# A change to a kernel

A Trainium2 kernel in raw Bass. Each change is traced through the code before it is run; then its result is given, and at the end why.

## The inputs

From the reference program:

~~~python
D_MODEL = 1024
BATCH = 1
SEQ = 256
DEPTH = 1
GRID_W = 64
CTX_LEN = 256
N_HEADS = 4
D_KEY = D_MODEL // 2
D_VAL = D_MODEL
HEAD_K = D_KEY // N_HEADS
HEAD_V = D_VAL // N_HEADS
DECAY_RANK = 16
DECAY_TAU = 16.0
CHUNK = 64
D_CONV = D_MODEL
CONV_W = 3
D_FF = ((-(-8 * D_MODEL // 3)) + 255) // 256 * 256
EPS = 1e-6
IN_SPLITS = (D_KEY, D_KEY, D_VAL, D_VAL, 2 * DECAY_RANK, D_CONV, D_CONV, D_CONV, D_MODEL, D_MODEL)
N_IN = sum(IN_SPLITS)
Q_BLOCK = 128
D_FF_2 = 2816
FFN_RES_WEIGHT = 0.5
ADA_SUBLAYERS = 3
ADA_WIDTH = ADA_SUBLAYERS * 3 * D_MODEL
MLA_HEADS = 8
MLA_Q_RANK = 256
MLA_KV_RANK = 128
MLA_NOPE = 64
MLA_ROPE = 32
MLA_V = 64
ROPE_THETA = 10000.0
CA_HEADS = 8
CA_HEAD_DIM = 64
CA_LEFT_CHUNKS = 8
CA_BAND = CA_LEFT_CHUNKS + 1
MAX_REL_DIST = 256
CA_WIDTH = CA_HEADS * CA_HEAD_DIM
MLA_OUT_WIDTH = MLA_HEADS * MLA_V
W_IN_COLS = MLA_Q_RANK + MLA_KV_RANK + MLA_ROPE + 3 * CA_WIDTH + 2 * D_MODEL
NEG_INF = -1e30
_drawn_inputs = setup_inputs
def setup_inputs(seed=0):
    out = dict(first_inputs(seed))
    for name, value in second_inputs(seed + 1).items():
        if name != "x":
            out[name + "_2"] = value
    return out
def setup_inputs(seed=0):
    import zlib
    import numpy as np
    out = dict(_drawn_inputs(seed))
    spreads = {}
    factors = {'ctx': 2.909,
     'c_ctx': 4.092,
     'b_ada': 4.261,
     'g_mix': 6.292,
     'w_dec_up': 3.168,
     'b_dec': 38.377,
     'g_head': 64.0,
     'g_ffn': 29.118,
     'g_final': 2.794,
     'mla_q_norm_2': 8.0,
     'mla_kv_norm_2': 3.252,
     'rel_bias_2': 4.617,
     'ffn2_norm_2': 3.999}
    for name, (base, spread) in spreads.items():
        noise = np.random.default_rng([zlib.crc32(name.encode()), seed]).standard_normal(out[name].shape)
        drawn = base * np.exp(spread * noise) if base else spread * noise
        out[name] = __import__('jax').numpy.asarray(drawn.astype(out[name].dtype))
    for name, factor in factors.items():
        out[name] = (out[name] * factor).astype(out[name].dtype)
    return out
~~~

## The kernel

This version passes the check below. Parts that the changes do not touch are left out, as marked.

~~~python
import math
from contextlib import ExitStack
import concourse.bass as bass
from concourse import mybir
F32 = mybir.dt.float32
F32R = mybir.dt.float32r
U32 = mybir.dt.uint32
I32 = mybir.dt.int32
ALU = mybir.AluOpType
ACT = mybir.ActivationFunctionType
AX = mybir.AxisListType
P = 128
D = 1024
T = 256
TT = T // P
KD = D // P
EPS = 1e-6
H1, HK, HV = 4, 128, 256
RANK = 16
CH = 64
NC = T // CH
DFF = 2816
NF = DFF // 256
H2 = 8
NOPE, ROPE, VD = 64, 32, 64
HR = ROPE // 2
QH = NOPE + ROPE
NEG = -1e30
# ... lines 29 to 35 stand in the diff
P1 = ([("dd", 0)] + [("k", n) for n in range(2)] + [("v", n) for n in range(4)] + [("q", n) for n in range(2)]
      + [(s, n) for n in range(4) for s in ("cb", "cc", "ch")] + [("g", n) for n in range(4)]
      + [("conv_out", n) for n in range(4)] + [(s, n) for s in ("ga", "gb") for n in range(4)]
      + [("gla_out", n) for n in range(4)] + [("mix_out", n) for n in range(4)])
P2 = ([("ql", 0), ("kl", 0), ("cq", 0), ("cq", 1), ("uq", 0), ("ck", 0), ("ck", 1), ("ukv", 0), ("cv", 0), ("cv", 1)]
      + [(s, n) for s in ("ga2", "gb2") for n in range(4)]
      + [("bra", n) for n in range(2)] + [("brb", n) for n in range(2)] + [("out2", n) for n in range(4)])
N1, N2, NFF = len(P1), len(P2), 3 * NF
BASE_FFN = [N1, N1 + NFF, N1 + 2 * NFF + N2]
BASE_P2 = N1 + 2 * NFF
UNITS = N1 + 3 * NFF + N2
DUAL = ("dd", "k", "v")
U_K, U_V, U_Q, U_CB = (P1.index((s, 0)) for s in ("k", "v", "q", "cb"))
TOKEN_MAJOR = ("v", "g", "mix_out", "ql", "kl", "cv", "out2")
def unit_banks(base, plan):
    banks, held, before = [], {}, []
    for n, (kind, m) in enumerate(plan):
        if n == 0:
            b = [0]
        elif kind in DUAL:
            b = [4, 7] if n % 2 == 0 else [5, 6]
        elif kind in ("uq", "ukv"):
            b = [0, 1, 2, 3]
        elif kind in ("bra", "brb"):
            b = [4, 5] if m % 2 == 0 else [6, 7]
        else:
            b = [4 + n % 2]
        before.append(sorted({held[x] for x in b if x in held}))
        for x in b:
            held[x] = n
        banks.append(b)
    return banks, before
BANKS1, BEFORE1 = unit_banks(0, P1)
BANKS2, BEFORE2 = unit_banks(0, P2)
DVE_EVACS = ("ch", "g", "gla_out", "mix_out", "bra", "brb", "out2")
def evac_counts(plan, start_act, start_dve):
    a, v, out = start_act, start_dve, []
    for kind, _ in plan:
        if kind in DVE_EVACS:
            v += 1
            out.append(("dve", v))
        else:
            a += 1
            out.append(("act", a))
    return out, a, v
EV1, A1, V1 = evac_counts(P1, 0, 0)
EV2, _, _ = evac_counts(P2, A1, V1)
JOBS = []
for _kind in ("mla", "ca"):
    JOBS += [(_kind, 0, (0, 2, 4, 6)), (_kind, 0, (1, 3, 5, 7))]
    JOBS += [(_kind, 1, hs) for hs in ((0, 2), (1, 3), (4, 6), (5, 7))]
NJ = len(JOBS)
ADA = []
for _blk, _col in ((0, 2), (0, 3), (0, 4), (0, 5),
                   (1, 0), (1, 1), (1, 2), (1, 3), (1, 4),
                   (1, 5), (1, 6), (1, 7),
                   (1, 8)):
    ADA += [(_blk, _col * D + 256 * n) for n in range(4)]
NADA1, NADAF, NADA2 = 16, 10, 12
ADA_P2 = NADA1 + 2 * NADAF
ADA_LAST = ADA_P2 + NADA2
MOD_STEP = {4: 0, 5: 1, 7: 2, 9: 3, 11: 4, 13: 5, 16: 6, 18: 7, 21: 8, 24: 9, 26: 10, 28: 11, 30: 12, 32: 13, 34: 14, 36: 15}
ADA_FFN = [n for n in range(len(ADA)) if NADA1 <= n < ADA_P2 or n >= ADA_LAST]
ADA_MIX = [n for n in range(len(ADA)) if n not in ADA_FFN]
LAST_STEPS = (0, NF - 4, NF - 3, NF - 2)
def ada_pos(n):
    return n if n < NADA1 else n - NADA1 if n < ADA_P2 else n - ADA_P2
GATE_UNITS = [0, 12, 24, 36, 48]
NORM_UNITS = {2: (4, 8), 3: (16, 20), 4: (28, 32), 5: (40, 44)}
VEC = {"g_mix": 0, "g_ffn": 8, "ffn1_norm_2": 16, "mix_norm_2": 24, "ffn2_norm_2": 32,
       "b_dec": 40, "w_conv": 48, "mla_q_norm_2": 72, "mla_kv_norm_2": 74}
NVEC = 75
PARTIAL = {2: 0, 5: 2}
BROWS = 48 + 72
ADA2_STEP = [1, 3, 5, 7, 9, 11, 12, 13, 14, 15, 16, 17]
def build(nc, a, out):
    with ExitStack() as ctx:
        def sb(name, shape, dt=F32):
            return ctx.enter_context(nc.sbuf_tensor(name, shape, dt))
        def sem(name):
# ... lines 116 to 127 left out
        ones = sb("ones", [P, P])
        twin = [ctx.enter_context(nc.psum_tensor(f"twin{i}", [P, 2, 512], F32)) for i in range(4)]
        bank = [twin[i // 2][:, i % 2, :] for i in range(8)]
# ... lines 131 to 165 left out
        acc = at(0, 20 * UC)
# ... lines 167 to 250 left out
        unit_used = sem("unit_used")
# ... lines 252 to 254 left out
        dve_chain = sem("dve_chain")
# ... lines 256 to 535 left out
        def norm_bank(n, b):
            return {0: (1, 2, 1, 2), 1: (4, 7, 4, 7), 2: (5, 6, 7, 2), 5: (4, 6, 7, 2)}.get(n, (4, 5, 6, 2))[b]
        def column_bank(n):
            return 7 if n in (3, 4) else 3
        def gate_bank(r):
            return {0: 6, 3: 2}.get(r, 4)
# ... lines 542 to 547 left out
        def head_group(n2, half):
            return {6: half, 7: 2 + half, 8: 4 + half, 9: 6 + half}.get(n2)
# ... lines 550 to 572 left out
        def _(pool):
# ... lines 574 to 644 left out
            nc.gpsimd.memset(ones[:], 1.0)
# ... lines 646 to 1029 left out
            run(bcol, bank[6][:, P:P + BROWS]).then_inc(vec_done, 1)
            squares(0)
            squares(1)
            start_quarter(0)
            split(1, count=2)
            start_quarter(1)
            start_quarter(2)
            start_quarter(3)
            split(2)
            for u in range(N1):
                if u and u not in (U_V, U_V + 1):
                    evac1(u - 1)
                if u:
                    split(u + 2)
                gla_front(u)
                gla_step(2 * (u - 1 - U_Q) + 1)
                if P1[u - 1][0] == "ch":
                    conv_tap(P1[u - 1][1])
                if P1[u - 2][0] == "ch":
                    conv_high(P1[u - 2][1])
                gla_step(2 * (u - U_Q))
                if u == U_CB + 7:
                    head_squares()
            partial_squares(2)
            evac1(N1 - 1)
            squares(2)
            modulate(2)
            ffn(0)
            piece_squares(0)
            modulate(3)
            ffn(1)
            piece_squares(1)
            modulate(4)
            second()
            squares(5)
            modulate(5)
            ffn(2)
            piece_squares(2)
            for t in range(TT):
                act.wait_ge(frs_done, 2 + t + 1)
                act.wait_ge(xg_piece, 4 + t + 1)
                run(XN[:, t, 512:D], xg[:, t, 512:D], scale=rstd[:, 14 + t:15 + t]).then_inc(out_act, 1)
        @block.tensor
        def _(pe):
            def mm(o, l, r, start, stop, **kw):
                return nc.tensor.matmul(o, l, r, start=start, stop=stop, **kw)
            def three(o, w, x, stat_w, first, last, **kw):
                (wh, wl), (xh, xl) = w, x
                for j, (p, q) in enumerate(((wh, xh), (wh, xl), (wl, xh))):
                    l, r = (p, q) if stat_w else (q, p)
                    ins = mm(o, l, r, first and j == 0, last and j == 2, **kw)
                return ins
            def step_product(u, o, x, half, token_major, k, start, w0=None, check=True):
                s = ring(u)
                wh = whi[s][:].rearrange("p (k w) -> p k w", k=KD)
                wl = wlo[s][:].rearrange("p (k w) -> p k w", k=KD)
                ms = slice(P * half, P * half + P)
                if token_major:
                    w, xx = (wh[:, k, :], wl[:, k, :]), (x[0][:, k, ms], x[1][:, k, ms])
                else:
                    ws = ms if w0 is None else slice(w0, w0 + P)
                    w, xx = (wh[:, k, ws], wl[:, k, ws]), (x[0][:, k, :], x[1][:, k, :])
                return three(o, w, xx, not token_major, start, k == KD - 1, skip_group_check=not check)
            def product(u, o, x, half, token_major, w0=None):
                for k in range(KD):
                    ins = step_product(u, o, x, half, token_major, k, k == 0, w0)
                return ins
            def first_product(u, o, x, halves, token_major, low, before, w0=None):
                each = 1 if low is hlo_done else 2
                for b in range(KD // each):
                    pe.wait_ge(low, before + b + 1)
                    for half in range(halves):
                        for k in range(each * b, each * b + each):
                            ins = step_product(u, o[:, T * half:T * half + T], x, half, token_major, k,
                                               k == 0 and half == 0, w0, False)
                return ins
            A, B = (A_hi, A_lo), (B_hi, B_lo)
            def keep_warm(b, count):
                for _ in range(count):
                    mm(bank[b][:, 0:P], ones[:], ones[:], True, True)
# ... lines 1110 to 1116 stand in the diff
                        for kk in range(2):
                            k = 2 * b + kk
                            c = T * kk + P * t
                            ins = nc.tensor.transpose(bank[norm_bank(n, b)][:, c:c + P], src[:, t, P * k:P * k + P],
# ... lines 1121 to 1127 stand in the diff
                pe.wait_ge(gr_in, 16 * (r + 1))
                for x in range(2):
                    c = UC * ada_pos(g0) + 512 * x
                    ins = mm(bank[gate_bank(r) + x][:], ones[:], acc[:, c:c + 512], True, True)
                ins.then_inc(gr_mm, 1)
            def shift_and_scale(n, b):
                pe.wait_ge(*ada_done(NORM_UNITS[n][1] + 3))
                for x in range(2):
# ... lines 1136 to 1142 stand in the diff
                    eng, count = ev[v]
                    pe.wait_ge(evac_sem[eng], count)
            def decay_products(g0):
                if g0 == 0:
                    pe.wait_ge(dec_in, 128)
                    pe.wait_ge(consts, 1)
                    pe.wait_ge(act_evac, EV1[0][1])
                else:
                    pe.wait_ge(z_min, 2 * g0)
                for g in (g0, g0 + 1):
                    d, p, order = gla_pass(g)
                    for h in range(2):
                        for i in range(4):
                            r, c = slice(32 * i, 32 * i + 32), HK * (2 * p + h)
                            o = T * (g % 2) + P * h
                            ins = mm(bank[i][:, o:o + P], wdec[r, d, c:c + HK], dd_out[r, :], True, True)
                ins.then_inc(zd_mm, 4)
            def turn_keys(g, src, done):
                src = pair3(src)
                for t in range(TT):
                    for h in range(2):
                        c = P * (2 * t + h)
                        ins = nc.tensor.transpose(bank[g][:, c:c + P], src[:, h, P * t:P * t + P], ident)
                ins.then_inc(done, 1)
            def ctx_state(g):
                d, p, order = gla_pass(g)
                pe.wait_ge(ktc_sb, g + 1)
                if g >= 2:
                    pe.wait_ge(s0_ready, g - 1)
                for h in range(2):
                    c = HV * (2 * p + h)
                    for t in range(TT):
                        ins = mm(bank[6 + g % 2][:, HV * h:HV * h + HV], k_tokc[g][:, t, h, :], v_c[:, t, c:c + HV],
                                 t == 0, t == TT - 1)
                ins.then_inc(s0_mm, 1)
            def chunk_state(g, n):
                d, p, order = gla_pass(g)
                c = order[n]
                t, off = c // 2, CH * (c % 2)
                rows = slice(off, off + CH)
                pe.wait_ge(kt_sb, g + 1)
                if n:
                    pe.wait_ge(v_add, kv_order(g, n - 1))
                elif g < 2:
                    pe.wait_ge(s0_ready, g + 3)
                else:
                    pe.wait_ge(sc_ready, g - 1)
                for h in range(2):
                    v0 = HV * (2 * p + h)
                    ins = mm(bank[6 + g % 2][:, HV * h:HV * h + HV], k_tok[g][rows, t, h, :],
                             v_l[rows, t, v0:v0 + HV], True, True)
                ins.then_inc(kv_mm, 1)
            def scores(g):
                d, p, order = gla_pass(g)
                q3, k3 = pair3(Qb[g]), pair3(Lb[g])
                pe.wait_ge(qm_done, q_order(g))
                pe.wait_ge(v_add, kv_order(g, 2))
                for h in range(2):
                    for c in range(NC):
                        for x in range(2):
                            js = CH * c + CH // 2 * x
                            i0, ni = (CH * c, CH) if x == d else (js, CH // 2)
                            r0, c0 = js % P, P * (2 * (c // 2) + h) + i0 % P
                            ins = mm(bank[6 + g % 2][r0:r0 + CH // 2, c0:c0 + ni], k3[:, h, js:js + CH // 2],
                                     q3[:, h, i0:i0 + ni], True, True)
                ins.then_inc(sc_mm, 1)
            def inside_chunks(g):
                d, p, order = gla_pass(g)
                pe.wait_ge(sc_ready, g + 1)
                for t in range(TT):
                    for h in range(2):
                        c = HV * (2 * p + h)
                        mm(bank[2 * t + p][:, HV * h:HV * h + HV], scT[g % 2][:, t, h, :], v_l[:, t, c:c + HV],
                           d == 0 and h == 0, False, skip_group_check=True)
            def between_chunks(g):
                d, p, order = gla_pass(g)
                q3 = pair3(Qb[g])
                pe.wait_ge(s_scaled, kv_order(g, 2))
                for t in range(TT):
                    for h in range(2):
                        for c in (2 * t, 2 * t + 1):
                            S = state(g, order.index(c))
                            off = CH * (c % 2)
                            ins = mm(bank[2 * t + p][off:off + CH, HV * h:HV * h + HV],
# ... lines 1227 to 1269 left out
            def ffn(f):
                u0, n0 = BASE_FFN[f], NF * f
                def up_step(u, b, half, k):
# ... lines 1273 to 1278 left out
                    if k:
                        mm(o[:, 0:T], wl, A_hi[:, k, :], False, False, skip_group_check=True)
                        return mm(o[:], wh, pair, False, k == KD - 1, skip_group_check=True)
                    mm(o[:], wh, pair, True, False, skip_group_check=True)
                    return mm(o[:, 0:T], wl, A_hi[:, k, :], False, False, skip_group_check=True)
# ... lines 1284 to 1328 left out
            def second():
                def job(slot):
                    if slot < NJ:
# ... lines 1332 to 1335 left out
                        for x, h in enumerate(heads):
# ... lines 1337 to 1341 left out
                            ins = mm(bank[score_bank(slot)][:, K * x:K * x + K], l, r, True, True)
# ... lines 1343 to 1351 left out
                    if 3 <= slot < NJ + 3:
# ... lines 1353 to 1357 left out
                        for x, h in enumerate(heads):
                            for kt in range(t + 1):
                                c = P * (x * (t + 1) + kt)
                                ins = mm(o[:, VD * h:VD * h + VD], pT[j % 2][:, c:c + P], v[:, kt, VD * h:VD * h + VD],
# ... lines 1362 to 1476 left out
            def start_modulation(q):
# ... lines 1478 to 1481 left out
                for k in range(KD):
                    for i in range(4):
                        x, m = divmod(i, 2)
                        ins = mm(bank[3][32 * i:32 * i + 32, 0:P], c_wide[:, k, :],
# ... lines 1486 to 1504 left out
            def decay_quarter(q):
# ... lines 1506 to 1510 left out
                for m in range(2):
                    k = 2 * q + m
                    for i in range(4):
                        x, th = 1 - i // 2, i % 2
                        ins = mm(bank[0][32 * i:32 * i + 32, 0:P], dd_w[:, k, 0:2 * RANK],
# ... lines 1516 to 1573 left out
                for half in range(2):
                    o = bank[1][:, 0:T] if half and (kind, n) == ("mix_out", 3) else \
                        bank[b[0]][:, T * half:T * half + T]
                    ins = product(u, o, x, half, kind in TOKEN_MAJOR)
                    if kind in DUAL:
                        ins = product(u, bank[b[1]][:, T * half:T * half + T], B, half, kind in TOKEN_MAJOR)
                    if half:
                        ins.then_inc(unit_used, 1)
                    elif (kind, n) == ("mix_out", 3):
                        ins.then_inc(half_out, 1)
                    gla(u, half)
                if kind == "ga":
                    pe.wait_ge(gt_done, n + 1)
                    if n >= 2:
                        pe.wait_ge(onlo_done, n - 1)
                    for m in range(2):
                        for t in range(TT):
                            c = T * m + P * t
                            f0 = HV * n + P * m
                            ins = nc.tensor.transpose(bank[6 + n % 2][:, c:c + P], on[:, t, f0:f0 + P], ident)
                    ins.then_inc(ont_tr, 1)
            norm(2)
            ffn(0)
            norm(3)
            ffn(1)
            norm(4)
            second()
            norm(5)
            ffn(2)
        @block.vector
        def _(dve):
            n_chain = [0]
            def link(ins):
                n_chain[0] += 1
                ins.then_inc(dve_chain, 1)
                dve.wait_ge(dve_chain, n_chain[0])
            def tt(o, x, y, op):
                return nc.vector.tensor_tensor(o, x, y, op)
            def ts(o, x, s1, s2, op0, op1=ALU.bypass):
                if s2 is None:
                    return nc.vector.tensor_scalar(o, x, s1, None, op0)
                return nc.vector.tensor_scalar(o, x, s1, s2, op0, op1)
            def stt(o, x, sc, y, op0, op1):
                return nc.vector.scalar_tensor_tensor(out=o, in0=x, scalar=sc, in1=y, op0=op0, op1=op1)
            def rest(o, x, hi):
                return tt(o, x, hi.bitcast(F32), ALU.subtract)
            def split(u, i=0, count=1):
                if isinstance(i, int) and u + 3 * i >= UNITS:
                    return
                dve.wait_ge(hi_ready, lin(3, i, u + 1))
                rest(wlo[ring(u)][:], raw[ring(u)][:], whi[ring(u)][:]).then_inc(lo_ready, count)
            def split_part(u, part):
                dve.wait_ge(hi_ready, u + 1)
                cs = slice(0, 3 * UC) if part == 0 else slice(3 * UC, KD * UC)
                ins = rest(wlo[ring(u)][:, cs], raw[ring(u)][:, cs], whi[ring(u)][:, cs])
                if part:
                    ins.then_inc(lo_ready, 1)
            def adapt(n, i, dst, blk):
                s = 0 if blk == 0 else 2
                arrived, count = ada_landing(n)
                dve.wait_ge(arrived, lin(16, i, count))
                for k in range(KD):
                    if k:
                        dve.wait_ge(ada_mac, lin(KD, i, KD * ada_order(n) + k))
                        ins = stt(dst, ada_raw[:, k, :], c3[:, k, s:s + 1], dst, ALU.mult, ALU.add)
                    else:
                        ins = ts(dst, ada_raw[:, k, :], c3[:, k, s:s + 1], None, ALU.mult)
                    ins.then_inc(ada_mac, 1)
            def adapt_half(n):
                m, h = n - n % 2, n % 2
                dst = acc[:, UC * ada_pos(m):UC * ada_pos(m) + 2 * UC]
                dve.wait_ge(*ada_landing(n))
                for k in range(4):
                    c = c3[:, 4 * h + k, 2:3]
                    if h or k:
                        dve.wait_ge(ada_mac, KD * ada_order(n) + 2 * k)
                        ins = stt(dst, ada_half[:, k, :], c, dst, ALU.mult, ALU.add)
                    else:
                        ins = ts(dst, ada_half[:, k, :], c, None, ALU.mult)
                    ins.then_inc(ada_mac, 2)
# ... lines 1654 to 1660 stand in the diff
                    ins = stt(scale[:, s, :], scale[:, s, :], 1.0, vec[:, gain:gain + KD], ALU.add, ALU.mult)
                ins.then_inc(as_done, 1)
            def gate_row(r):
                dve.wait_ge(gr_mm, r + 1)
                for x in range(2):
                    g = GR[:, 512 * x:512 * x + 512]
                    ins = tt(g, g, bank[gate_bank(r) + x][:], ALU.add)
                ins.then_inc(gr_done, 1)
            def norm(n):
                src, dst = (ctxX if n == 0 else xg if n == 3 else X), norm_source(n)
                for t in range(TT):
                    c = 2 * n + t
                    dve.wait_ge(rstd_done, c + 1)
                    ts(dst[:, t, :], src[:, t, :], rstd[:, c:c + 1], None, ALU.mult).then_inc(xn_done, 1)
            def start_copy(q):
                dve.wait_ge(start_mm, q + 1)
                nc.vector.tensor_copy(start_rows[q], bank[3][:, 0:P]).then_inc(start_row, 1)
            def start_columns(q):
                k = slice(2 * q, 2 * q + 2)
                v = bank[3][:, T:T + P].rearrange("p (x k s) -> p x s k", x=2, k=2)[:, :, 0:2, :]
                both = [P, 2, 2]
                if q:
                    start_copy(q)
                dve.wait_ge(start_cols, q + 1)
                if q == 0:
                    dve.wait_ge(vec_done, 1)
                tt(shift[:, :, k], v[:, 0], bcol[:, 2 * q:2 * q + 2].unsqueeze(1).to_broadcast(both), ALU.add)
                c = KD + 2 * q
                link(tt(scale[:, :, k], v[:, 1], bcol[:, c:c + 2].unsqueeze(1).to_broadcast(both), ALU.add))
                g = VEC["g_mix"] + 2 * q
                stt(scale[:, :, k], scale[:, :, k], 1.0, vec[:, g:g + 2].unsqueeze(1).to_broadcast(both),
                    ALU.add, ALU.mult).then_inc(start_mod, 1)
            def start_quarter(q):
                ks = slice(2 * q, 2 * q + 2)
                start_columns(q)
                dve.wait_ge(start_mod, q + 1)
                dve.wait_ge(tr_done, start_turned(1, q))
                for m in range(2):
                    k = 2 * q + m
                    ins = ts(start_h[0][q][:, m, :], bank[norm_bank(1, q)][:, T * m:T * m + T],
                             scale[:, 0, k:k + 1], shift[:, 0, k:k + 1], ALU.mult, ALU.add)
                ins.then_inc(h_dve, 1)
                for s, (hi, lo) in ((1, (B_hi, B_lo)), (0, (A_hi, A_lo))):
                    dve.wait_ge(hhi_done, 2 * q + (1 if s else 2))
                    rest(lo[:, ks, :], start_h[s][q], hi[:, ks, :]).then_inc(hlo_done, 2)
            def affine(n, k):
                return ts(HF[:, k, :], bank[norm_bank(n, k // 2)][:, k % 2 * T:k % 2 * T + T],
                          scale[:, 0, k:k + 1], shift[:, 0, k:k + 1], ALU.mult, ALU.add)
            def norm_low(n):
                h, (hi, lo) = HF, norm_dest(n)
                def own(k):
                    dve.wait_ge(tr_done, 4 * n + k // 2 + 1)
                    affine(n, k).then_inc(h_dve, 1)
                def low(k):
                    dve.wait_ge(hhi_done, norm_count(n, k))
                    if k % 4 >= 2:
                        dve.wait_ge(h_dve, h_count(n, k))
                    rest(lo[:, k, :], h[:, k, :], hi[:, k, :]).then_inc(hlo_done, 1)
                dve.wait_ge(as_done, n - 1)
                own(2)
                low(0)
                own(3)
                low(1)
                low(2)
                own(6)
                low(3)
                own(7)
                for k in range(4, KD):
                    low(k)
            def conv(n):
                def tap(j, m):
                    c = VEC["w_conv"] + KD * j + 2 * n + m
                    return vec[:, c:c + 1]
                u4 = uS.rearrange("p (m r t) -> p m r t", m=2, t=CH)
                y4 = yS.rearrange("p (m r t) -> p m r t", m=2, t=CH)
                dve.wait_ge(tap_done, n + 1)
                for m in range(2):
                    y = y4[:, m, :, 1:CH]
                    ins = stt(y, u4[:, m, :, 0:CH - 1], tap(0, m), y, ALU.mult, ALU.add)
                link(ins)
# ... lines 1741 to 1833 left out
            def sums(g):
# ... lines 1835 to 1906 left out
            def gla_front(u):
                if u == U_K:
                    log_decays(0)
                    sums(0)
                    sums(1)
                if u == U_K + 1:
                    log_decays(2)
                    sums(2)
                    split(U_V + 2)
                    sums(3)
# ... lines 1917 to 1942 left out
            def ffn(f):
# ... lines 1944 to 1959 left out
                def step(i, m):
# ... lines 1961 to 1964 left out
                    if f < 2:
                        n1 = NADA1 + NADAF * f
                        if isinstance(i, int):
                            dst = acc[:, UC * (NADAF * f + i):UC * (NADAF * f + i) + UC]
                        else:
                            dst = acc[:, bass.ds(lin(UC, i, UC * NADAF * f), UC)]
                        adapt(n1, i, dst, ADA[n1 + m][0])
                    elif m in LAST_STEPS and i == m:
                        n1 = ADA_LAST + LAST_STEPS.index(m)
                        adapt(n1, 0, acc[:, UC * ada_pos(n1):UC * ada_pos(n1) + UC], ADA[n1][0])
# ... lines 1975 to 2175 left out
            for u in range(N1):
# ... lines 2177 to 2191 left out
                if u in MOD_STEP:
                    n = MOD_STEP[u]
                    adapt(n, 0, acc[:, UC * ada_pos(n):UC * ada_pos(n) + UC], ADA[n][0])
# ... lines 2195 to 2249 left out
~~~

## The check

Each version is built for the chip and then run in the instruction-level simulator with its race detector on. The run must end, and the outputs must be finite and agree with the reference within bounds. A version can fail by a data race, a semaphore race, a deadlock, NaN or inf, wrong values, a read of memory that it has not written, or a refusal by the build. The simulator fills memory that was never written with NaN and refuses most reads of bytes that still belong to an earlier tile. The race detector takes semaphore waits and drains, with what follows from them, as order. Queue order serves between TensorE's matmuls and transposes, except in the row-tile case below; on another engine it does not order a compute instruction's write after an earlier compute instruction's read, whatever the distance. It also counts as data races, when nothing orders them, two engines on one PSUM bank and 32-partition quadrant, reads included; two matmuls from different row tiles of one tiling mode into one bank and quadrant; and two Pool instructions in which different Q7 cores both read or both write the same 16 partitions, the cores being counted from each operand's start partition. A wait on an engine's compute instruction covers its earlier compute instructions. Most reads of SBUF or PSUM bytes last written under another tensor's name are refused, padding included.

## Change 1, to the kernel above

~~~diff
--- before.py
+++ after.py
@@ -29,7 +29,7 @@
 QR, KVR = 256, 128
 UC = 256
 RING = 3
-KW = 32
+KW = 24
 Q0, K0, V0, G0, DD0 = 0, 512, 1024, 2048, 3072
 CB0, CC0, CHH0, GA0, GB0 = 3104, 4128, 5152, 6176, 7200
 QL0, KL0, CQ0, CK0, CV0, SA0, SB0 = 0, 256, 416, 928, 1440, 1952, 2976
@@ -1110,7 +1110,10 @@
             def norm(n):
                 src = norm_source(n)
                 shift_and_scale(n, column_bank(n))
+                warm = {2: 4, 5: 5}.get(n, 3)
                 for t in range(TT):
+                    if n == 3:
+                        keep_warm(warm, 4 if t else 6)
                     for b in range(4):
                         if b == 0:
                             pe.wait_ge(xn_done, 2 * n + t + 1)
@@ -1121,7 +1124,7 @@
                                                       ident)
                         if t == TT - 1:
                             ins.then_inc(tr_done, 1)
-                keep_warm({2: 4, 5: 5}.get(n, 3), 3)
+                keep_warm(warm, 3)
             def gate(r):
                 g0 = GATE_UNITS[r]
                 pe.wait_ge(*ada_done(g0 + 3))
@@ -1136,7 +1139,7 @@
                     for k in range(KD):
                         c = UC * ada_pos(NORM_UNITS[n][x]) + P * k
                         o = KW * (KD * x + k)
-                        ins = mm(bank[b][:, o:o + KW], acc[:, c:c + P], ones[:, 0:KW], True, True)
+                        ins = mm(bank[b][:, o:o + P], acc[:, c:c + P], ones[:], True, True)
                 ins.then_inc(as_mm, 1)
             def wait_banks(u, before, ev):
                 for v in before:
@@ -1654,7 +1657,7 @@
             def columns(n, b, gain, bias0, src):
                 dve.wait_ge(as_mm, n - 1)
                 for s in src:
-                    sums = bank[b][:].rearrange("p (k w) -> p k w", w=KW)[:, :, 0]
+                    sums = bank[b][:, 0:2 * KD * KW].rearrange("p (k w) -> p k w", w=KW)[:, :, 0]
                     sh, sc = sums[:, 0:KD], sums[:, KD:2 * KD]
                     tt(shift[:, s, :], sh, bcol[:, bias0:bias0 + KD], ALU.add)
                     link(tt(scale[:, s, :], sc, bcol[:, bias0 + KD:bias0 + 2 * KD], ALU.add))
~~~

### Trace

1. Hunks in order.
 - `KW` goes from 32 to 24, which changes the column stride in the shift/scale sums.
 - `norm(n)` on TensorE names `warm`. For n == 3 it adds `keep_warm(warm, 6)` before t = 0 and `keep_warm(warm, 4)` before t = 1, both into bank 3.
 - The trailing `keep_warm` now takes `warm`, with the same values as before.
 - `shift_and_scale` now writes `o:o + P` with all of `ones`, in bank 7 for n = 3, 4 and bank 3 otherwise.
 - `columns` on VectorE reads `bank[b][:, 0:2 * KD * KW]` at stride 24.

2. Do the wider writes fit one bank? o = 24·(8x+k). First trip (x=0, k=0): 0:128. Middle (x=1, k=0): 192:320. Last (x=1, k=7): 360:488. The limit is 512 fp32 columns, so all sixteen stay inside.

3. Does a wide write destroy a column that is read later? The reader wants columns 0, 24, ..., 360. Product j writes 24j to 24j+127, and product j+1 starts at 24j+24, so no later product touches column 24j. Earlier products put their own sums there, and product j overwrites them with start=True. The Trainium skill's PSUM page says that a `first_mm` matmul overwrites, and its TensorE page that matmuls complete in program order. Each column read therefore ends with its own unit's sum.

4. Is the reader's shape right? 2·8·24 = 384 = 16 groups of 24, and `[:, :, 0]` gives sixteen columns. `sums[:, 0:KD]` and `sums[:, KD:2 * KD]` are shift and scale as before. `as_mm` is still raised by the last product and awaited by `dve.wait_ge(as_mm, n - 1)`. All columns up to 383 are written. `ones` is [128, 128], filled by the Pool memset, and `keep_warm` already uses it whole, so the operand is legal. Other uses of KW, if any, stand in omitted lines.

5. Is the refactored trailing call unchanged? n=2 gives bank 4, n=5 bank 5, the others bank 3. It still follows all transposes and hence both `xn_done` waits.

6. Who owns bank 3 at the first added call? For n = 3 the TensorE order is: `ffn(0)`, then `shift_and_scale(3, 7)`, then `keep_warm(3, 6)`, and only then `pe.wait_ge(xn_done, 2 * n + t + 1)`, which is 7. The added writes to bank[3][:, 0:128] are thus issued straight after ffn(0)'s products and the sixteen sums.

7. What does ffn(0) leave in PSUM? Its down product is T × D = 256 × 1024 fp32, which over 128 partitions is 2048 columns, or four banks. It accumulates over the 11 trips while the up products use full 512-column outputs for (hi, lo) pairs. The printed maps point to the location. After an FFN the sums go to bank 7 instead of 3, transposes start in 4, 5, 6, and bank 2 is used only at b = 3, after `xn_done`. `column_bank` avoids 3 exactly for n = 3, 4, where it would be written before any wait on the FFN output's reader. That fits the output lying in banks 0 to 3. The assignment itself is in omitted lines, so this is inference.

8. Does a wait before the added call cover the reads of bank 3? The only printed wait in `shift_and_scale` is `ada_done(NORM_UNITS[3][1] + 3)`, which is unit 23. Units 16 to 25 are adapted one per FFN trip, so unit 23 belongs to trip 7 of 0..10. It finishes before the down product is even complete and says nothing of its evacuation. `xn_done` 7 would likely cover it: VectorE raises it on a compute instruction of `norm(3)`, which stands behind all of its own `ffn(0)`. That wait stands behind the new call.

9. What follows in bank 3? TensorE runs six matmuls with start=True into columns 0:128 while the FFN result there still awaits the reader. The write and that read are unordered, and both touch one bank in every quadrant. At t = 1, `keep_warm(3, 4)` sits after the wait for 7. If all reads precede the first normalised tile, that one is ordered. The t = 0 call has no such cover.

10. Could value damage show first? Overwritten sums would corrupt `xg`, but the race detector reports the unordered pair itself. No wait forms a new cycle and no semaphore count changes, so deadlock and semaphore race stay unlikely. The stride change holds on all sixteen columns. The deciding fault is the early warm-up write into bank 3 against the evacuation of ffn(0)'s output. The forecast is a data race, with doubt left only by the omitted FFN tail.

Verdict before the run: it fails with a data race (chance of passing: 22 in 100).

### Result

The version failed with a data race.

~~~text
PsumBankConflict: PSUM bank conflict (core 0): DVE READ(twin1) and the earlier PE WRITE(twin1) both use PSUM bank 3, partitions 0-31, and nothing orders them: the earlier instruction is PE instruction #3855 and engine DVE is only synchronized with PE instructions through #3837.
Prior Instruction I-5779 :  PE Matmult out=[dt.float32@twin1_set+512:[[1024, 128], [1, 128]]] in=[dt.float32@ones_set:[[128, 128], [1, 128]], dt.float32@ones_set:[[128, 128], [1, 128]]] start_tensor_calc=True stop_tensor_calc=True tile_size=(128, 128) tile_position=(0, 0) 
Current Instruction I-9785 : DVE TensorScalarPtr wait:S[unit_used]>=78 out=[dt.float32@arena_set+12800:[[22272, 128], [1, 512]]] in=[dt.float32@twin1_set+512:[[1024, 128], [1, 512]], 1, dt.float32@arena_set+5632:[[22272, 128], [1, 512]]] op0=AluOpType.mult reverse0=False op1=AluOpType.mult reverse1=False apply_transpose=False is_tensor_scalar_addr=False is_scalar_tensor_tensor=True is_tensor_tensor_scan=False negate_second_output=False  update:S[dve_chain]++1
~~~

## Trying a fix

Step 9 of the trace found this fault: PE #3855 is a `keep_warm` Matmult from `ones` into twin1+512, bank 3, while the DVE TensorScalarPtr reading that bank waits only for `unit_used` 78 and is ordered with PE through #3837. The six products need a bank already free; the four need one drained by `xn_done` 7.

~~~diff
--- before.py
+++ after.py
@@ -1113,6 +1113,6 @@
                 warm = {2: 4, 5: 5}.get(n, 3)
                 for t in range(TT):
-                    if n == 3:
-                        keep_warm(warm, 4 if t else 6)
+                    if n == 3 and t:
+                        keep_warm(0, 4)
                     for b in range(4):
                         if b == 0:
@@ -1136,4 +1136,6 @@
             def shift_and_scale(n, b):
                 pe.wait_ge(*ada_done(NORM_UNITS[n][1] + 3))
+                if n == 3:
+                    keep_warm(b, 6)
                 for x in range(2):
                     for k in range(KD):
~~~

The six products now enter bank 7 where the sums already wrote safely; `start=True` sums replace their columns before `as_mm` rises. The other four enter bank 0 after `xn_done` 7, likely behind the read of the first token tile's FFN output, since that tile is normalised from it. Counts stay the same. The left-out FFN tail, and a fault hidden behind the first, remain the risk, and a small one against a likely pass. Chance of passing: 87 in 100.

The patched version passed the check.

The run confirms that no reported hazard is left in the simulator; the patched version was not run on a chip. The patch cures the fault and adds no wait. It gives up the place of the six warm-ups: they now come before the sixteen sums. Moving the other four to bank 0 rests on left-out FFN lines, as the forecast's "likely" allows, and no run tested that hunk alone or showed it to be needed.

## Why change 1 failed

The rule comes from the check: two engines on one PSUM bank and 32-partition quadrant need an order, reads included. Before the change, TensorE's first warm-up after `ffn(0)` was the trailing call, behind the `xn_done` waits for both token tiles.

On trn2 the result could be wrong too. The Trainium skill's PSUM page describes collisions with wrong reads, and a warm-up that lands first replaces FFN sums with 128.

The trace in hindsight. The forecast was right, and for the real cause. Steps 8 and 9 decided it, and both hold. Step 7 placed the FFN output in banks 0 to 3 by inference from left-out lines; the message bears it out for bank 3 alone. Step 9's condition on the t = 1 call is met: the message names VectorE as the reader of bank 3, and VectorE issues all of `ffn(0)` before `norm(3)`. The same pass supports steps 2 to 4 on the stride of 24 and the 128-column sums.

To carry over. When dummy warm-up matmuls are placed ahead of a wait, check that the bank they overwrite has already been evacuated under some earlier wait, because the wait they now precede may have been the only order between the evacuation and the write.
